# A change to a kernel

A Trainium2 kernel in Tile for eight cores. Each change is traced through the code before it is run; then its result is given, and at the end why.

## The inputs

From the reference program:

~~~python
D_MODEL = 2048
BATCH = 1
SEQ = 256
DEPTH = 2
HEAD_DIM = 128
N_HEADS_BRANCH = 4
BRANCH_WIDTH = N_HEADS_BRANCH * HEAD_DIM
N_BRANCHES = 4
MIX_WIDTH = N_BRANCHES * BRANCH_WIDTH
MLA_Q_RANK = 384
MLA_KV_RANK = 256
MLA_NOPE = 128
MLA_ROPE = 64
MLA_V = 128
ROPE_THETA = 10000.0
DILATED_PATTERNS = ((128, 1), (512, 4), (2048, 16))
IDX_HEADS = 16
IDX_DIM = 64
TOPK_MAX = 256
DIFF_QK_DIM = HEAD_DIM // 2
REL_BUCKETS = 32
REL_MAX_DIST = 2048
N_BIAS_HEADS = 3 * N_HEADS_BRANCH
Q_BLOCK = 128
NORM_EPS = 1e-6
NEG_INF = -1e30
IN_SPLITS = (
    ("a_cq", MLA_Q_RANK), ("a_ckv", MLA_KV_RANK), ("a_krope", MLA_ROPE),
    ("b_q", BRANCH_WIDTH), ("b_k", BRANCH_WIDTH), ("b_v", BRANCH_WIDTH),
    ("c_q", BRANCH_WIDTH), ("c_k", BRANCH_WIDTH), ("c_v", BRANCH_WIDTH),
    ("c_qidx", IDX_HEADS * IDX_DIM), ("c_kidx", IDX_DIM), ("c_widx", IDX_HEADS),
    ("d_q", BRANCH_WIDTH), ("d_k", BRANCH_WIDTH), ("d_v", BRANCH_WIDTH),
    ("gate", MIX_WIDTH),
)
def setup_float32(seed: int = 0) -> dict:
    key = jax.random.key(0)
    ks = jax.random.split(key, 20)
    f32 = jnp.float32
    def nrm(k, shape, s):
        return jax.random.normal(k, shape, f32) * s
    def gain(k, shape):
        return 1.0 + 0.05 * jax.random.normal(k, shape, f32)
    return {
        "x": nrm(ks[0], (BATCH, SEQ, D_MODEL), 1.0),
        "c": nrm(ks[1], (BATCH, D_MODEL), 1.0),
        "w_ada": nrm(ks[2], (DEPTH, D_MODEL, 3 * D_MODEL), 0.5 * D_MODEL ** -0.5),
        "b_ada": nrm(ks[3], (DEPTH, 3 * D_MODEL), 0.02),
        "g_pre": gain(ks[4], (DEPTH, D_MODEL)),
        "g_post": gain(ks[5], (DEPTH, D_MODEL)),
        "w_in": nrm(ks[6], (DEPTH, D_MODEL, IN_WIDTH), D_MODEL ** -0.5),
        "g_q_a": gain(ks[7], (DEPTH, MLA_Q_RANK)),
        "w_uq_a": nrm(ks[8], (DEPTH, MLA_Q_RANK, N_HEADS_BRANCH * (MLA_NOPE + MLA_ROPE)), MLA_Q_RANK ** -0.5),
        "g_kv_a": gain(ks[9], (DEPTH, MLA_KV_RANK)),
        "w_ukv_a": nrm(ks[10], (DEPTH, MLA_KV_RANK, N_HEADS_BRANCH * (MLA_NOPE + MLA_V)), MLA_KV_RANK ** -0.5),
        "lam_q1": nrm(ks[11], (DEPTH, DIFF_QK_DIM), 0.1),
        "lam_k1": nrm(ks[12], (DEPTH, DIFF_QK_DIM), 0.1),
        "lam_q2": nrm(ks[13], (DEPTH, DIFF_QK_DIM), 0.1),
        "lam_k2": nrm(ks[14], (DEPTH, DIFF_QK_DIM), 0.1),
        "g_sub_d": gain(ks[15], (DEPTH, HEAD_DIM)),
        "w_out": nrm(ks[16], (DEPTH, MIX_WIDTH, D_MODEL), MIX_WIDTH ** -0.5),
        "rel_bias": nrm(ks[17], (REL_BUCKETS, N_BIAS_HEADS), 0.5),
    }
def setup_float32(seed=0):
    import zlib
    import numpy as np
    out = dict(_drawn_inputs(seed))
    spreads = {}
    factors = {'g_q_a': 8.0,
     'g_kv_a': 6.258,
     'lam_q1': 3.455,
     'lam_k1': 3.439,
     'lam_q2': 4.1,
     'lam_k2': 4.663,
     'g_sub_d': 3.466}
    for name, (base, spread) in spreads.items():
        noise = np.random.default_rng([zlib.crc32(name.encode()), seed]).standard_normal(out[name].shape)
        drawn = base * np.exp(spread * noise) if base else spread * noise
        out[name] = __import__('jax').numpy.asarray(drawn.astype(out[name].dtype))
    for name, factor in factors.items():
        out[name] = (out[name] * factor).astype(out[name].dtype)
    return out
def setup_inputs():
    return {k: jnp.asarray(v).astype(jnp.bfloat16) for k, v in setup_float32(0).items()}
~~~

## The kernel

This version passes the check below. Parts that the changes do not touch are left out, as marked.

~~~python
import math
from contextlib import ExitStack
import ml_dtypes
import numpy as np
import concourse.bass as bass
from concourse import mybir
from concourse.kernels.custom_comms.operand import DstId, remote_transfer
from concourse.libnrt import PhysicalAddress, get_dma_mask_from_physical, logical_to_physical_core_id
BF = mybir.dt.bfloat16
F32 = mybir.dt.float32
ACT = mybir.ActivationFunctionType
ALU = mybir.AluOpType
AX = mybir.AxisListType
NEG = -1e30
EPS = 1e-6
GROUP = [list(range(8))]
AG = "R p f -> S p R f"
A2A = "R p S f -> S p R f"
def input_shard_spec():
    return {}
def _bucket(n):
    n = np.asarray(n)
    nf = np.maximum(n, 16).astype(np.float32)
    large = 16 + (np.log(nf / np.float32(16)) / np.float32(math.log(2048 / 16)) * np.float32(16)).astype(np.int32)
    large = np.minimum(large, 31)
    return np.where(n < 16, n, large)
def _consts():
# ... lines 28 to 33 left out
    mult = (n <= 128).astype(int) + (n % 4 == 0) + (n % 16 == 0)
    add = np.zeros((12, 512), np.float32)
# ... lines 36 to 45 left out
    pk[:, _bucket(n[ok]), 160 + t[ok]] = 1.0
    pk[:, 32:44, 160:672] = add
    for e in range(2):
        for g in range(2):
# ... lines 50 to 69 left out
    pf[6:8, :, 65] = s128
    return {"pk": pk.astype(bf), "pf": pf}
NPK = 1132
def kernel(tc, ins, outs):
    nc = tc.nc
    pid = nc.partition_id()
    C = {k: nc.inline_tensor(v, name="cst_" + k) for k, v in _consts().items()}
    E = mybir.EngineType
    with ExitStack() as es:
        W = es.enter_context(tc.sbuf_pool(name="wts", bufs=1))
        P = es.enter_context(tc.sbuf_pool(name="keep", bufs=1))
        T = es.enter_context(tc.sbuf_pool(name="tmp", bufs=1))
        psA = es.enter_context(tc.psum_pool(name="psA", bufs=3))
        psB = es.enter_context(tc.psum_pool(name="psB", bufs=5))
        gbd = nc.dram_tensor("gbias", (12, 33, 288), BF)
        bufs = {}
        def shared(name, shape, dt=BF):
            bufs[name] = P.tile(shape, dt, name=name)
# ... lines 88 to 92 left out
        for l in range(2):
# ... lines 94 to 98 left out
            ):
                key = f"{nm}_{l}"
                if l == 1 and nm in ("v", "k", "mM"):
                    bufs[key] = bufs[f"{nm}_0"]
                else:
                    shared(key, shp, dt)
                if nm == "h":
                    for hf in range(2):
                        bufs[f"h{'AB'[hf]}_{l}"] = bufs[key][:, hf]
                        names.append(f"h{'AB'[hf]}_{l}")
                    continue
                names.append(key)
        shared("xo", [128, 8, 512])
        names += ["xo0", "xo1"]
        uniq = {id(t): t for n, t in bufs.items() if n[:2] not in ("hA", "hB")}
        cc = es.enter_context(tc.collective(replica_groups=GROUP, shared_outs=[t[:] for t in uniq.values()], sems=len(names)))
        semof = dict(zip(names, cc.sems))
        es.enter_context(tc.manual_schedule(engines={E.PE, E.DVE, E.Activation, E.SP}))
        def flat(ap):
            return ap.rearrange("p a b c -> p a (b c)") if len(ap.shape) == 4 else ap
        def allgather(name, src):
            n = cc.remote_dma_broadcast_einops(flat(bufs[name][:]), src, remote_sem=semof[name], repeat=AG)
            cc.wait_inc(semof[name], n, acquire=[bufs[name][:]])
        def alltoall(name, src):
            n = cc.remote_dma_broadcast_einops(flat(bufs[name][:]), src, remote_sem=semof[name], rearrange=A2A)
            cc.wait_inc(semof[name], n, acquire=[bufs[name][:]])
        def mm_ps(name="mm"):
            return psA.tile([128, 512], F32, name=name, tag="mm")
        def sm_ps(name="sm", dt=F32):
            return psB.tile([128, 512 if dt == F32 else 1024], dt, name=name, tag="sm")
        mm = nc.tensor.matmul
        V, S = nc.vector, nc.scalar
        big_loads = []
        def dep(ins_, on, why):
            tc.add_manual_dep(ins_.ins, on.ins.name, mybir.DependencyInfo(mybir.DependencyClass.Sync, mybir.DependencyReason.DATA), reason=why)
        gate = {}
        def wload(out, in_):
            ins_ = nc.sync.dma_start(out=out, in_=in_)
            if len(big_loads) >= 6:
                dep(ins_, big_loads[-2], "load depth")
            if gate.get("on") is not None:
                dep(ins_, gate["on"], "load gate")
            gate["on"] = None
            big_loads.append(ins_)
        pid_pe = nc.tensor.snap(pid % 2)
        wada, win, wmisc, wout, wuq, wukv = {}, {}, {}, {}, {}, {}
        def load_ada(l, s, parts=(0, 1)):
            if 0 in parts:
                wada[l, s] = W.tile([128, 16, 256], BF, name=f"wada{l}{s}", tag=f"wada{s}")
            src = ins["w_ada"][l].rearrange("(k p) n -> p k n", p=128)
            for hf in parts:
                wload(wada[l, s][:, 8 * hf:8 * hf + 8, :], src[:, 8 * hf:8 * hf + 8, bass.ds(pid * 256 + s * 2048, 256)])
# ... lines 151 to 162 left out
        def load_misc(l):
            wmisc[l] = W.tile([128, 8, 256], BF, name=f"wmisc{l}", tag="wmisc")
            src = ins["w_in"][l].rearrange("(u k p) n -> p u k n", u=2, k=8)
            wload(wmisc[l][:], src[:, bass.ds(parity, 1), :, bass.ds(starts["m"], 256)].squeeze(1))
        def load_slot(l, s, parts=(0, 1)):
            if 0 in parts:
                win[l, s] = W.tile([128, 16, 256], BF, name=f"win{l}{s}", tag=f"win{s}")
            t = win[l, s]
            src = ins["w_in"][l].rearrange("(k p) n -> p k n", p=128)
            for u in parts:
                ks = slice(8 * u, 8 * u + 8)
                wload(t[:, ks, :], src[:, ks, bass.ds(starts[s], 256)])
        def load_out(l, parts=(0, 1)):
            if 0 in parts:
                wout[l] = W.tile([128, 16, 256], BF, name=f"wout{l}", tag="wout")
            src = ins["w_out"][l].rearrange("(k p) n -> p k n", p=128)
            for hf in parts:
                wload(wout[l][:, 8 * hf:8 * hf + 8, :], src[:, 8 * hf:8 * hf + 8, bass.ds(pid * 256, 256)])
        def load_uq(l):
            wuq[l] = W.tile([128, 3, 768], BF, name=f"wuq{l}", tag="wuq")
            wload(wuq[l][:], ins["w_uq_a"][l].rearrange("(k p) n -> p k n", p=128))
        def load_ukv(l):
            wukv[l] = W.tile([128, 2, 1024], BF, name=f"wukv{l}", tag="wukv")
            wload(wukv[l][:], ins["w_ukv_a"][l].rearrange("(k p) n -> p k n", p=128))
        ones = P.tile([128, 128], BF, name="ones")
        V.memset(ones[:], 1.0)
        epst = P.tile([128, 1], F32, name="epst")
        V.memset(epst[:], EPS)
        nhalf = P.tile([128, 1], F32, name="nhalf")
        V.memset(nhalf[:], -0.5)
        def warm(func):
            scr = T.tile([128, 1], F32, name="scr")
            S.activation(scr[:], epst[:], func)
        xown = T.tile([32, 2048], BF, name="xown", tag="big")
        nc.sync.dma_start(out=xown[:], in_=ins["x"][0, bass.ds(pid * 32, 32), :])
        pk = P.tile([128, NPK], BF, name="pk")
        nc.scalar.dma_start(out=pk[:, 0:160], in_=C["pk"][bass.ds(pid, 1), :, 0:160].squeeze(0))
        crow = T.tile([16, 128], BF, name="crow")
        nc.scalar.dma_start(out=crow[:], in_=ins["c"][0].rearrange("(a p) -> a p", p=128))
        load_ada(0, 0)
        warm(ACT.Sqrt)
        vrow = T.tile([74, 128], BF, name="vrow")
        nc.sync.dma_start(out=vrow[0:32, :], in_=ins["g_pre"].rearrange("l (a p) -> (l a) p", p=128))
# ... lines 206 to 208 left out
        brow = T.tile([96, 128], BF, name="brow")
# ... lines 210 to 212 left out
        pf = P.tile([128, 66], F32, name="pf")
        relb = P.tile([44, 12], BF, name="relb")
        lamv = T.tile([1, 4, 128], BF, name="lamv")
        gsub = P.tile([128, 256], F32, name="gsub")
        gsub0 = T.tile([1, 256], BF, name="gsub0")
        nc.sync.dma_start(out=relb[0:32, :], in_=ins["rel_bias"][:, :])
        for i, nm in enumerate(("lam_q1", "lam_k1", "lam_q2", "lam_k2")):
            nc.sync.dma_start(out=lamv[:, i, :], in_=ins[nm].rearrange("l d -> (l d)").unsqueeze(0))
        nc.sync.dma_start(out=gsub0[:], in_=ins["g_sub_d"].rearrange("l d -> (l d)").unsqueeze(0))
        nc.sync.dma_start(out=relb[32:44, :], in_=C["pk"][0, 32:44, 1120:1132])
        ident = pk[:, 0:128]
        delta = pk[:, 128:160]
        onehot = pk[0:44, 160:672]
        rep = pk[0:32, 672:800]
# ... lines 227 to 229 left out
        fill = P.tile([128, 512], BF, name="fill")
        V.memset(fill[:], 0.5)
        def busy(n):
            ps = sm_ps("busy")
            for _ in range(n):
                mm(ps[:, :], lhsT=ones[:], rhs=fill[:], start=True, stop=True)
        def over_k(v, k=16):
            return v.unsqueeze(1).to_broadcast([128, k, 32])
        def over_i(v, k=16):
            return v.unsqueeze(2).to_broadcast([128, k, 32])
        def ssq_mm(ps, sq, n, c0=0):
            for k in range(n):
                mm(ps[:, c0:c0 + 32], lhsT=ones[:], rhs=sq[:, k, :], start=(k == 0), stop=(k == n - 1))
        def inv_std(ps, parts, tag):
            w = 32 * len(parts)
            std = T.tile([128, w], F32, name="std_" + tag)
            for i, width in enumerate(parts):
                S.activation(std[:, 32 * i:32 * i + 32], ps[:, 32 * i:32 * i + 32], ACT.Sqrt, bias=epst[:, 0:1], scale=1.0 / width)
            inv = T.tile([128, w], F32, name="inv_" + tag)
            V.reciprocal(inv[:], std[:])
            return inv
        xps = sm_ps("xps", BF)
        for k in range(16):
            nc.tensor.transpose(xps[:, 32 * k:32 * k + 32], xown[:, 128 * k:128 * k + 128], ident[0:32, 0:32])
        xT = P.tile([128, 16, 32], F32, name="xT0")
        sqx = T.tile([128, 16, 32], BF, name="sqx", tag="a1")
        S.activation(sqx[:].rearrange("p a b -> p (a b)"), xps[:, 0:512], ACT.Square)
        V.tensor_copy(xT[:].rearrange("p a b -> p (a b)"), xps[:, 0:512])
        xss = sm_ps("xss")
        ssq_mm(xss, sqx, 16)
        inv = inv_std(xss, (2048.0,), "x")
        xr = T.tile([128, 16, 32], BF, name="hsend", tag="b1")
        for hf, nm in enumerate(("hA_0", "hB_0")):
            ks = slice(8 * hf, 8 * hf + 8)
            V.tensor_tensor(xr[:, ks], xT[:, ks], over_k(inv[:, 0:32], 8), ALU.mult)
            allgather(nm, xr[:, ks].rearrange("p a b -> p (a b)"))
        busy(4)
        cps = sm_ps("cps", BF)
        nc.tensor.transpose(cps[:, 0:16], crow[:, :], ident[0:16, 0:16])
        th = T.tile([128, 16], F32, name="th")
        S.activation(th[:], cps[:, 0:16], ACT.Tanh, scale=0.5)
        warm(ACT.Exp)
        sc2 = T.tile([128, 16], F32, name="sc2")
        V.scalar_tensor_tensor(sc2[:], th[:], 1.0, cps[:, 0:16], op0=ALU.add, op1=ALU.mult)
        silc = P.tile([128, 16], BF, name="silc")
        V.tensor_scalar(silc[:], sc2[:], 0.5, None, op0=ALU.mult)
        vT = P.tile([128, 224], F32, name="vT")
        gpre = [vT[:, 16 * l:16 + 16 * l] for l in range(2)]
# ... lines 278 to 281 left out
        def mod_gather(l, parts, name):
# ... lines 283 to 290 left out
            m0 = P.tile([128, n], F32, name="mh" + name)
            S.activation(m0[:], mps[0][:, 0:n], ACT.Copy)
            mt = P.tile([128, n], F32, name="ms" + name)
            ms_ = V.tensor_tensor(mt[:], m0[:], mps[1][:, 0:n], ALU.add)
            allgather(name, mt[:])
            return ms_
        amul, shift, gg = {}, {}, {}
        def make_pre(l, buf, off):
            a = P.tile([128, 8, 2], F32, name=f"amul{l}")
            sh = P.tile([128, 8, 2], F32, name=f"shift{l}")
            b = bada[:, l].rearrange("p s (r t) -> p s r t", t=2)
            V.tensor_tensor(sh[:], buf[:, :, off:off + 2], b[:, 0], ALU.add)
            V.scalar_tensor_tensor(a[:], buf[:, :, off + 2:off + 4], 1.0, b[:, 1], op0=ALU.add, op1=ALU.add)
            af = a[:].rearrange("p r t -> p (r t)")
            V.tensor_tensor(af, af, gpre[l], ALU.mult)
            amul[l], shift[l] = af, sh[:].rearrange("p r t -> p (r t)")
        def make_gate(l, buf, off):
            g = P.tile([128, 8, 2], F32, name=f"gg{l}")
            b = bada[:, l].rearrange("p s (r t) -> p s r t", t=2)
            V.tensor_tensor(g[:], buf[:, :, off:off + 2], b[:, 2], ALU.add)
            gf = g[:].rearrange("p r t -> p (r t)")
            V.tensor_tensor(gf, gf, gpost[l], ALU.mult)
            gg[l] = gf
        vps = sm_ps("vps", BF)
        nc.tensor.transpose(vps[:, 0:74], vrow[:, :], ident[0:74, 0:74])
        nc.tensor.transpose(vps[:, 128:224], brow[:, :], ident[0:96, 0:96])
        V.tensor_copy(vT[:, 0:74], vps[:, 0:74])
        V.tensor_copy(vT[:, 128:224], vps[:, 128:224])
# ... lines 319 to 323 left out
        load_slot(0, "k", (0,))
        busy(8)
        make_pre(0, bufs["modA"], 0)
        for k in range(16):
            v = bufs["h_0"][:, k // 8, :, k % 8, :]
            if k % 3 == 2:
                S.activation(v, v, ACT.Identity, bias=shift[0][:, k:k + 1], scale=amul[0][:, k:k + 1])
            else:
                V.tensor_scalar(v, v, amul[0][:, k:k + 1], shift[0][:, k:k + 1], op0=ALU.mult, op1=ALU.add)
        bias = P.tile([128, 3, 256], BF, name="bias")
        csq = P.tile([64, 2, 32], F32, name="csq")
        nlam = P.tile([128, 2], F32, name="nlam")
        def setup_lambda():
            lprod = T.tile([1, 2, 128], F32, name="lprod")
            V.tensor_tensor(lprod[:], lamv[:, 0:4:2, :], lamv[:, 1:4:2, :], ALU.mult)
            lsum = T.tile([1, 2, 2], F32, name="lsum")
            V.reduce_sum(lsum[:], lprod[:].rearrange("p a (l d) -> p a l d", l=2), axis=AX.X)
            lexp = T.tile([1, 2, 2], F32, name="lexp")
            S.activation(lexp[:], lsum[:], ACT.Exp)
            lrow = T.tile([1, 2], F32, name="lrow")
            V.tensor_tensor(lrow[:], lexp[:, 1, :], lexp[:, 0, :], ALU.subtract)
            lhl = T.tile([1, 2, 2], BF, name="lhl")
            V.tensor_copy(lhl[:, 0], lrow[:])
            V.tensor_tensor(lhl[:, 1], lrow[:], lhl[:, 0], ALU.subtract)
            warm(ACT.Sqrt)
            return lhl
        def setup_tables(lhl):
            lps = sm_ps("lps")
            for u in range(2):
                mm(lps[:, 0:2], lhsT=ones[0:1, :], rhs=lhl[:, u], start=(u == 0), stop=(u == 1))
            mm(lps[:, 256:512], lhsT=ones[0:1, :], rhs=gsub0[:], start=True, stop=True)
            for l in range(2):
                lam0 = 0.8 - 0.6 * math.exp(-0.3 * l)
                V.tensor_scalar(nlam[:, l:l + 1], lps[:, l:l + 1], -lam0, None, op0=ALU.add)
                c = slice(128 * l, 128 * l + 128)
                S.activation(gsub[:, c], lps[:, 256 + 128 * l:384 + 128 * l], ACT.Copy, scale=1.0 - lam0)
            bps = sm_ps("bps")
            mm(bps[0:12, :], lhsT=relb[:], rhs=onehot, start=True, stop=True)
            gtab = T.tile([12, 512], BF, name="gtab", tag="c1")
            S.activation(gtab[:], bps[0:12, :], ACT.Copy)
            return gtab
        def setup_rest(gtab, qev):
            V.tensor_scalar(csq[:], csk, 192 ** -0.5, None, op0=ALU.mult)
            gate["on"] = qev
            load_slot(0, "v", (1,))
            nc.sync.dma_start(out=gbd[:, 0:32, :], in_=gtab[:, bass.ds(224 - pid * 32, 288)].unsqueeze(1).to_broadcast([12, 32, 288]))
            load_uq(0)
            load_ukv(0)
            rows = gbd[:, :, :].rearrange("h i t -> h (i t)")[:, 31:31 + 32 * 287].rearrange("h (i f) -> h i f", f=287)
            for h in range(4):
                nc.sync.dma_start(out=bias[32 * h:32 * h + 32, :, :], in_=rows[h:12:4, :, 0:256].rearrange("b i f -> i b f"))
            load_slot(0, "g")
            load_out(0)
        def layer(l, early, late_loads, mods):
            B = lambda nm: bufs[f"{nm}_{l}"]
            def hT(k):
                return B("h")[:, k // 8, :, k % 8, :]
            def slot_mm(ps, s, t, k0=0, k1=16):
                r = [mm(ps[:, 0:256], lhsT=win[l, s][:, k, 128 * t:128 * t + 128], rhs=hT(k), start=(k == 0), stop=(k == 15))
                     for k in range(k0, k1)]
                return r[0]
            def si(ps, w=256):
                return ps[:, 0:w].rearrange("p (s i) -> p s i", s=8)
            q0 = mm_ps("q0")
            q1 = mm_ps("q1")
            first = slot_mm(q0, "q", 0, 0, 8)
            slot_mm(q1, "q", 1, 0, 8)
            if l == 1:
                early(first)
            else:
                lhl = setup_lambda()
            mp = [sm_ps("misc") for _ in range(2)]
# ... lines 396 to 399 left out
            sM = T.tile([128, 8, 2, 32], F32, name="sM", tag="t2")
            S.activation(sM[:, :, 0, :], si(mp[0]), ACT.Copy)
            sev = V.tensor_copy(sM[:, :, 1, :], si(mp[1]))
            alltoall(f"mM_{l}", sM[:].rearrange("p s t i -> p s (t i)"))
# ... lines 404 to 411 left out
            qsend = T.tile([128, 8, 2, 32], BF, name="qsend", tag="a1")
            V.tensor_scalar(qsend[:, :, 0, :], si(q0), pf[:, 64:65], None, op0=ALU.mult)
            sh_ = T.tile([128, 8, 32], F32, name="shcol")
            R = B("mM")[:].rearrange("p (c u) t i -> p c u (t i)", u=2)
            V.tensor_tensor(sh_[:].rearrange("p (c t) i -> p c (t i)", t=2), R[:, :, 0], R[:, :, 1], ALU.add)
            sqm = T.tile([128, 5, 32], BF, name="sqm")
            S.activation(sqm[:], sh_[:, 0:5], ACT.Square)
            qev = S.activation(qsend[:, :, 1, :], si(q1), ACT.Copy, scale=pf[:, 64:65])
            if l == 1:
                gate["on"] = qev
# ... lines 422 to 424 left out
            kx = T.tile([128, 32], BF, name="kx")
# ... lines 426 to 429 left out
            krh = T.tile([80, 32], BF, name="krh")
            V.tensor_copy(krh[0:64, :], sh_[0:64, 5, :])
            V.tensor_copy(krh[64:80, :], sh_[64:80, 6, :])
            krl = T.tile([64, 32], BF, name="krl")
            V.tensor_tensor(krl[:], sh_[0:64, 5, :], krh[0:64, :], ALU.subtract)
            ksend = T.tile([128, 2, 256], BF, name="ksend", tag="b1")
            k0 = mm_ps("k0")
            slot_mm(k0, "k", 0, 0, 8)
            mss = sm_ps("mss")
            ssq_mm(mss, sqm[:, 0:3], 3, 0)
            ssq_mm(mss, sqm[:, 3:5], 2, 32)
            rps = sm_ps("rps")
            mm(rps[0:64, 0:32], lhsT=rot, rhs=krh[0:64, :], start=True, stop=False)
# ... lines 443 to 447 left out
            wsel = T.tile([128, 4, 32], BF, name="wsel")
            V.tensor_tensor(wsel[:], rps[:, 128:256].rearrange("p (g i) -> p g i", g=4),
                            delta.unsqueeze(1).to_broadcast([128, 4, 32]), ALU.mult)
            ms = T.tile([128, 5, 32], BF, name="ms")
            kf = T.tile([64, 3, 32], F32, name="kf")
            V.tensor_tensor(kf[:, 0], sh_[0:64, 5, :], csk[:, 0], ALU.mult)
            V.tensor_tensor(kf[:, 1], rps[0:64, 0:32], csk[:, 1], ALU.mult)
            V.tensor_tensor(kf[:, 2], kf[:, 0], kf[:, 1], ALU.add)
            V.tensor_copy(ms[0:64, 2, :], kf[:, 2])
            V.tensor_tensor(ms[64:128, 2, :], kf[:, 2], ms[0:64, 2, :], ALU.subtract)
            cn = T.tile([128, 5, 32], F32, name="cn")
            for t in (3, 4, 0, 1, 2):
                gv = gkv[l][:, t - 3:t - 2] if t >= 3 else gq[l][:, t:t + 1]
                iv = minv[:, 32:64] if t >= 3 else minv[:, 0:32]
                V.scalar_tensor_tensor(cn[:, t], sh_[:, t], gv, iv, op0=ALU.mult, op1=ALU.mult)
                if t == 4:
                    V.tensor_copy(ms[:, 0:2], cn[:, 3:5])
                    V.tensor_tensor(ms[:, 3:5], cn[:, 3:5], ms[:, 0:2], ALU.subtract)
                    allgather(f"ky_{l}", ms[:].rearrange("p t i -> p (t i)"))
            ky = B("ky")
            chi = T.tile([128, 3, 32], BF, name="chi")
            clo = T.tile([128, 3, 32], BF, name="clo")
            V.tensor_copy(chi[:], cn[:, 0:3])
            V.tensor_tensor(clo[:], cn[:, 0:3], chi[:], ALU.subtract)
            slot_mm(k0, "k", 0, 8, 16)
            S.activation(ksend[:, 0, :], k0[:, 0:256], ACT.Copy, scale=pf[:, 65:66])
            qr_ = B("q")
            rl = [T.tile([128, 256], BF, name=f"rl{i}") for i in range(4)]
            sps = sm_ps("sps")
            mm(sps[0:32, 0:256], lhsT=ident[0:32, 0:32], rhs=cmask[0:32, :], start=True, stop=False)
            ge = ((0, 0), (1, 0), (0, 1), (1, 1))
            k1 = mm_ps("k1")
# ... lines 480 to 487 left out
            slot_mm(k1, "k", 1, 8, 16)
            kev = S.activation(ksend[:, 1, :], k1[:, 0:256], ACT.Copy, scale=pf[:, 65:66])
            if l == 1:
                gate["on"] = kev
# ... lines 492 to 497 left out
            sc0 = T.tile([32, 256], F32, name="sc0")
            scw = T.tile([32, 256], F32, name="scw")
            m8 = T.tile([32, 8], F32, name="m8")
            cmk = T.tile([32, 256], BF, name="cmk")
# ... lines 502 to 515 left out
            def step(n=1):
                for _ in range(n):
                    next(tk, None)
            step(2)
            vT_ = T.tile([128, 2, 256], BF, name="vT_", tag="a1")
# ... lines 521 to 534 left out
            qxh = T.tile([64, 128], BF, name="qxh")
            qxl = T.tile([64, 128], BF, name="qxl")
            S.activation(qxh[:], qrp[0:64, 0:128], ACT.Copy)
            qnh = T.tile([128, 128], BF, name="qnh")
            qnl = T.tile([128, 128], BF, name="qnl")
            S.activation(qnh[:], qnp[:, 0:128], ACT.Copy)
            step(6)
            V.tensor_tensor(qxl[:], qrp[0:64, 0:128], qxh[:], ALU.subtract)
            step()
            V.tensor_tensor(qnl[:], qnp[:, 0:128], qnh[:], ALU.subtract)
            step()
            wukT = T.tile([128, 4, 2, 128], BF, name="wukT", tag="t2")
            wtp = sm_ps("wtp", BF)
            for h in range(4):
                for lt in range(2):
                    c0 = (2 * h + lt) * 128
                    nc.tensor.transpose(wtp[:, c0:c0 + 128], wukv[l][:, lt, 256 * h:256 * h + 128], ident)
            S.activation(wukT[:].rearrange("p a b c -> p (a b c)"), wtp[:, 0:1024], ACT.Copy)
            slot_mm(v0, "v", 0, 8, 16)
            S.activation(vT_[:, 0, :], v0[:, 0:256], ACT.Copy)
            qro = sm_ps("qro")
            mm(qro[0:64, 0:128], lhsT=rot, rhs=qxh[:], start=True, stop=False)
# ... lines 557 to 565 left out
            qlh = T.tile([128, 256], BF, name="qlh")
            qll = T.tile([128, 256], BF, name="qll")
            S.activation(qlh[:], qlp[:, 0:256], ACT.Copy, scale=192 ** -0.5)
            ckc = T.tile([128, 2, 8, 32], BF, name="ckc", tag="b1")
            S.activation(ckc[:], ky[:, :, 0:2, :].rearrange("p r t i -> p t r i"), ACT.Copy)
            S.activation(vT_[:, 1, :], v1[:, 0:256], ACT.Copy)
            qf = T.tile([64, 3, 4, 32], F32, name="qf")
            hi4 = lambda ps: ps[0:64, 0:128].rearrange("p (h i) -> p h i", h=4)
            V.tensor_tensor(qf[:, 0], hi4(qrp), csq[:, 0, :].unsqueeze(1).to_broadcast([64, 4, 32]), ALU.mult)
            V.tensor_tensor(qf[:, 1], hi4(qro), csq[:, 1, :].unsqueeze(1).to_broadcast([64, 4, 32]), ALU.mult)
            step()
            V.tensor_tensor(qf[:, 2], qf[:, 0], qf[:, 1], ALU.add)
            step()
            qrh = T.tile([128, 128], BF, name="qrh")
            qrl = T.tile([64, 128], BF, name="qrl")
            qf2 = qf[:, 2].rearrange("p h i -> p (h i)")
            V.tensor_copy(qrh[0:64, :], qf2)
            V.tensor_copy(qrh[64:128, :], qf2)
            V.tensor_tensor(qrl[:], qf2, qrh[0:64, :], ALU.subtract)
            V.scalar_tensor_tensor(qll[:], qlp[:, 0:256], 192 ** -0.5, qlh[:], op0=ALU.mult, op1=ALU.subtract)
            step()
            def smax(ps, tag):
                nm = T.tile([128, 1], F32, name="nm" + tag)
                V.reduce_max(nm[:], ps[:, 0:256], axis=AX.X, negate=True)
                p = T.tile([128, 256], BF, name="p" + tag)
                sm = T.tile([128, 1], F32, name="sm" + tag)
                S.activation(p[:], ps[:, 0:256], ACT.Exp, bias=nm[:, 0:1], accum_out=sm[:, 0:1])
                return p, sm
            def recip(sm, tag):
                rs = T.tile([128, 1], F32, name="rs" + tag)
                V.reciprocal(rs[:], sm[:])
                return rs
            def normed(p, rs, tag, eng=V):
                pn = T.tile([128, 256], BF, name="pn" + tag)
                if eng is V:
                    V.tensor_scalar(pn[:], p[:], rs[:, 0:1], None, op0=ALU.mult)
                else:
                    S.activation(pn[:], p[:], ACT.Copy, scale=rs[:, 0:1])
                return pn
            def transposed(pn, tag):
                pt = sm_ps("pt" + tag, BF)
                for kt in range(2):
                    nc.tensor.transpose(pt[:, 128 * kt:128 * kt + 128], pn[:, 128 * kt:128 * kt + 128], ident)
                s = T.tile([128, 2, 128], BF, name="pT" + tag)
                S.activation(s[:].rearrange("p a b -> p (a b)"), pt[:, 0:256], ACT.Copy)
                return s
            kall = B("k")
            bq = T.tile([128, 2, 2, 32], BF, name="bq")
            V.tensor_copy(bq[:], kall[:, 6:8, :, bass.ds(pid * 32, 32)])
            vtp = sm_ps("vtp", BF)
            for tt in range(2):
                for t in range(2):
                    c0 = 256 * tt + 128 * t
                    nc.tensor.transpose(vtp[:, c0:c0 + 128], vT_[:, t, 128 * tt:128 * tt + 128], ident)
            vsend = T.tile([128, 512], BF, name="vsend", tag="c1")
            vev = S.activation(vsend[:], vtp[:, 0:512], ACT.Copy)
            allgather(f"v_{l}", vsend[:])
            vall = B("v")
            g0 = mm_ps("g0")
            slot_mm(g0, "g", 0, 0, 8)
            lgB = sm_ps("lgB")
            mm(lgB[:, 0:256], lhsT=ident, rhs=bias[:, 0, :], start=True, stop=False)
            for h in range(4):
                mm(lgB[32 * h:32 * h + 32, 0:256], lhsT=bq[:, h // 2, h % 2, :], rhs=kall[:, h // 2, h % 2, :], start=False, stop=True)
            lgD = []
            for s in range(2):
                ps = sm_ps(f"lgD{s}")
                mm(ps[:, 0:256], lhsT=ident, rhs=bias[:, 2, :], start=True, stop=False)
                for h in range(4):
                    mm(ps[32 * h:32 * h + 32, 0:256], lhsT=qr_[64 * s:64 * s + 64, 6 + h // 2, h % 2, :],
# ... lines 636 to 645 left out
            gsend = T.tile([128, 8, 2, 32], BF, name="gsend", tag="b1")
            tg = T.tile([128, 256], F32, name="tg0", tag="a1")
            S.activation(tg[:], g0[:, 0:256], ACT.Tanh, scale=0.5)
            rB = recip(smB, "B")
            pnB = normed(pB, rB, "B")
# ... lines 651 to 653 left out
            lr = T.tile([128, 1], F32, name="lr")
            V.tensor_tensor(lr[:], rD2[:], nlam[:, l:l + 1], ALU.mult)
            aD = T.tile([128, 256], BF, name="aD")
            V.scalar_tensor_tensor(aD[:], pD2[:], lr[:, 0:1], pn1[:], op0=ALU.mult, op1=ALU.add)
            V.scalar_tensor_tensor(gsend[:, :, 0, :], tg[:].rearrange("p (s i) -> p s i", s=8), 1.0, si(g0), op0=ALU.add, op1=ALU.mult)
            step(20)
            ckT = sm_ps("ckT", BF)
            for kt in range(2):
                for lt in range(2):
                    c0 = (2 * kt + lt) * 128
                    nc.tensor.transpose(ckT[:, c0:c0 + 128], ckc[:, lt, 4 * kt:4 * kt + 4, :].rearrange("p a b -> p (a b)"), ident)
            pTB = transposed(pnB, "B")
            pTD = transposed(aD, "D")
            ckN = T.tile([128, 2, 256], BF, name="ckN")
            S.activation(ckN[:].rearrange("p a b -> p (a b)"), ckT[:, 0:512], ACT.Copy)
            slot_mm(g1, "g", 1, 8, 16)
            late_loads()
            tg1 = T.tile([128, 256], F32, name="tg1", tag="c1")
            S.activation(tg1[:], g1[:, 0:256], ACT.Tanh, scale=0.5)
            lgA = sm_ps("lgA")
            mm(lgA[:, 0:256], lhsT=ident, rhs=cmask, start=True, stop=False)
            for lt in range(2):
                c = slice(128 * lt, 128 * lt + 128)
                mm(lgA[:, 0:256], lhsT=qlh[:, c], rhs=ky[:, :, lt, :], start=False, stop=False)
                mm(lgA[:, 0:256], lhsT=qlh[:, c], rhs=ky[:, :, 3 + lt, :], start=False, stop=False)
                mm(lgA[:, 0:256], lhsT=qll[:, c], rhs=ky[:, :, lt, :], start=False, stop=False)
            mm(lgA[:, 0:256], lhsT=qrh[:, :], rhs=ky[:, :, 2, :], start=False, stop=False)
            mm(lgA[:, 0:256], lhsT=qrl[:, :], rhs=ky[0:64, :, 2, :], start=False, stop=True)
            gev = V.scalar_tensor_tensor(gsend[:, :, 1, :], tg1[:].rearrange("p (s i) -> p s i", s=8), 1.0, si(g1), op0=ALU.add, op1=ALU.mult)
            if l == 1:
                gate["on"] = gev
# ... lines 685 to 688 left out
            def gated(b, o):
                mx = T.tile([128, 128], BF, name=f"mxs{b}")
                ev = V.scalar_tensor_tensor(mx[:], o, 0.5, gall[:, 128 * b:128 * b + 128], op0=ALU.mult, op1=ALU.mult)
                allgather(f"mx{b}_{l}", mx[:])
                return ev
            def pv(pT, r0, tag):
                o = sm_ps("o" + tag)
                for h in range(4):
                    for kt in range(2):
                        mm(o[:, 32 * h:32 * h + 32], lhsT=vall[:, r0 + h // 2, kt, 128 * (h % 2):128 * (h % 2) + 128],
                           rhs=pT[:, kt, 32 * h:32 * h + 32], start=(kt == 0), stop=(kt == 1))
                return o
            oD = sm_ps("oD")
            for h in range(4):
# ... lines 703 to 706 left out
            sqd = T.tile([128, 128], F32, name="sqd")
            ssd = T.tile([128, 1], F32, name="ssd")
            S.activation(sqd[:], oD[:, 0:128], ACT.Square, scale=128 ** -0.5, accum_out=ssd[:, 0:1])
            lgC = sm_ps("lgC")
            mm(lgC[:, 0:256], lhsT=ident, rhs=bias[:, 1, :], start=True, stop=False)
            mm(lgC[:, 0:256], lhsT=rep, rhs=cmk[:], start=False, stop=False)
            for h in range(4):
                mm(lgC[32 * h:32 * h + 32, 0:256], lhsT=qr_[:, h // 2, h % 2, :], rhs=kall[:, 2 + h // 2, h % 2, :], start=False, stop=True)
            busy(1)
            rA = recip(smA, "A")
            pnA = normed(pA, rA, "A")
            pC, smC = smax(lgC, "C")
            pTA = transposed(pnA, "A")
            busy(2)
            gated(1, oB[:, 0:128])
            rdd = T.tile([128, 1], F32, name="rdd")
            nc.gpsimd.tensor_tensor(ssd[:], ssd[:], epst[:], ALU.add)
            nc.gpsimd.tensor_tensor(rdd[:], ssd[:], nhalf[:], ALU.pow)
            od = T.tile([128, 128], BF, name="od")
            V.scalar_tensor_tensor(od[:], oD[:, 0:128], rdd[:, 0:1], gsub[:, 128 * l:128 * l + 128], op0=ALU.mult, op1=ALU.mult)
            odT = sm_ps("odT", BF)
            nc.tensor.transpose(odT[:, 0:128], od[:], ident)
            rC = recip(smC, "C")
            pnC = normed(pC, rC, "C")
            olp = sm_ps("olp")
            for lt in range(2):
                for kt in range(2):
                    mm(olp[:, 128 * lt:128 * lt + 128], lhsT=ckN[:, kt, 128 * lt:128 * lt + 128], rhs=pTA[:, kt, :],
                       start=(kt == 0), stop=(kt == 1))
            olat = T.tile([128, 2, 128], BF, name="olat")
            S.activation(olat[:].rearrange("p a b -> p (a b)"), olp[:, 0:256], ACT.Copy)
            gated(3, odT[:, 0:128])
            pTC = transposed(pnC, "C")
            oA = sm_ps("oA")
            for h in range(4):
                for lt in range(2):
                    mm(oA[:, 32 * h:32 * h + 32], lhsT=wukv[l][:, lt, 256 * h + 128:256 * h + 256],
                       rhs=olat[:, lt, 32 * h:32 * h + 32], start=(lt == 0), stop=(lt == 1))
            warm(ACT.Sqrt)
            gated(0, oA[:, 0:128])
            oC = pv(pTC, 2, "C")
            cev = gated(2, oC[:, 0:128])
            if l == 0:
                late_loads2(cev)
            yps = [mm_ps("yps") for _ in range(2)]
            def y_mm(b, first=False, last=False):
                for t in range(2):
                    for h in range(4):
                        mm(yps[t][:, 0:256], lhsT=wout[l][:, 4 * b + h, 128 * t:128 * t + 128], rhs=B(f"mx{b}")[:, :, h, :],
                           start=(first and h == 0), stop=(last and h == 3))
            y_mm(1, first=True)
            y_mm(3)
            mod_gather(l, (2,), ("modB", "modD")[l])
            y_mm(0)
            y_mm(2, last=True)
            ysend = T.tile([128, 8, 2, 32], BF, name="ysend", tag="b1")
            S.activation(ysend[:, :, 0, :], si(yps[0]), ACT.Copy)
            yev = V.tensor_copy(ysend[:, :, 1, :], si(yps[1]))
            if l == 0:
                late_loads3(yev)
            alltoall(f"y_{l}", ysend[:].rearrange("p s t i -> p s (t i)"))
            mods()
            yT = B("y")[:].rearrange("p r t i -> p (r t) i")
            sqy = T.tile([128, 16, 32], BF, name="sqy", tag="a1")
            S.activation(sqy[:, 0:8], yT[:, 0:8], ACT.Square)
            V.tensor_tensor(sqy[:, 8:16], yT[:, 8:16], yT[:, 8:16], ALU.mult)
            z = T.tile([128, 16, 32], F32, name="z", tag="big")
            V.tensor_tensor(z[:], yT, over_i(gg[l]), ALU.mult)
            yss = sm_ps("yss")
            ssq_mm(yss, sqy, 16)
            busy(6 if l == 0 else 0)
            yinv = inv_std(yss, (2048.0,), "x")
            z2 = T.tile([128, 16, 32], F32, name="z2", tag="t2")
            return z, yinv, z2
        def halves():
            return (slice(0, 8), slice(8, 16))
        def late_loads():
            load_ada(0, 2)
            load_ada(1, 0, (0,))
        def late_loads2(on):
            gate["on"] = on
            load_ada(1, 0, (1,))
            load_ada(1, 1)
        def late_loads3(on):
            gate["on"] = on
            load_slot(1, "q")
            load_misc(1)
            load_uq(1)
        def loads_1(first):
            gate["on"] = first
            load_slot(1, "k")
        def mods0():
            mod_gather(1, (0, 1), "modC")
            make_gate(0, bufs["modB"], 0)
        def mods1():
            make_gate(1, bufs["modD"], 0)
        z, yinv, z2 = layer(0, lambda f: None, late_loads, mods0)
        x1 = P.tile([128, 16, 32], F32, name="xT1")
        sq1 = T.tile([128, 16, 32], BF, name="sqx", tag="a1")
        for ks in halves():
            V.tensor_tensor(z2[:, ks], z[:, ks], over_k(yinv[:, 0:32], 8), ALU.mult)
            V.tensor_tensor(x1[:, ks], xT[:, ks], z2[:, ks], ALU.add)
            S.activation(sq1[:, ks], x1[:, ks], ACT.Square)
        make_pre(1, bufs["modC"], 0)
        xss1 = sm_ps("xss1")
        ssq_mm(xss1, sq1, 16)
        busy(10)
        xa = T.tile([128, 16, 32], F32, name="xa", tag="big")
        V.tensor_tensor(xa[:], x1[:], over_i(amul[1]), ALU.mult)
        inv1 = inv_std(xss1, (2048.0,), "x")
        xb = T.tile([128, 16, 32], F32, name="z2", tag="t2")
        hs = T.tile([128, 16, 32], BF, name="hsend", tag="b1")
        for hf, nm in enumerate(("hA_1", "hB_1")):
            ks = slice(8 * hf, 8 * hf + 8)
            V.tensor_tensor(xb[:, ks], xa[:, ks], over_k(inv1[:, 0:32], 8), ALU.mult)
            V.tensor_tensor(hs[:, ks], xb[:, ks], over_i(shift[1][:, ks], 8), ALU.add)
            allgather(nm, hs[:, ks, :].rearrange("p a b -> p (a b)"))
        z, yinv, z2 = layer(1, loads_1, lambda: None, mods1)
        xo = T.tile([128, 16, 32], BF, name="xob", tag="b1")
        ops = sm_ps("ops", BF)
        xos = bufs["xo"][:, 0, :]
        for ks in halves():
            V.tensor_tensor(z2[:, ks], z[:, ks], over_k(yinv[:, 0:32], 8), ALU.mult)
            V.tensor_tensor(xo[:, ks], x1[:, ks], z2[:, ks], ALU.add)
            for k in range(ks.start, ks.stop):
                qd = k // 4
                nc.tensor.transpose(ops[32 * qd:32 * qd + 32, 128 * (k % 4):128 * (k % 4) + 128], xo[:, k, :], ident)
            hp = slice(8 * ks.start, 8 * ks.start + 64)
            S.activation(xos[hp, :], ops[hp, 0:512], ACT.Copy)
        for arm in tc.SwitchCoreId([E.Pool, E.SP], n=256):
            rank = arm.logical % 8
            home = logical_to_physical_core_id(arm.logical - rank, arm.node_id_4 & 1, trn_type="TRN2")
            to = PhysicalAddress.from_phys(home)
            for u in range(2):
                hp = slice(64 * u, 64 * u + 64)
                sem = semof[f"xo{u}"]
                if rank:
                    mask = get_dma_mask_from_physical(int(arm) % 128, home)
                    cc.remote_dma_fused([remote_transfer(
                        dst_ids=[DstId(rid=to.rid, pnc=to.pnc)], dma_engine_mask=mask, remote_sem=sem.sem,
                        src=xos[hp, :], dst=bufs["xo"][hp, rank, :])])
                    continue
                n = 0
                for r in range(1, 8):
                    src = logical_to_physical_core_id(arm.logical + r, arm.node_id_4 & 1, trn_type="TRN2")
                    n += bin(get_dma_mask_from_physical(src, home)).count("1")
                cc.wait_inc(sem, n, acquire=[bufs["xo"][hp, :, :]])
                for qd in (2 * u, 2 * u + 1):
                    nc.sync.dma_start(out=outs[0][0, :, 512 * qd:512 * qd + 512].rearrange("(r i) c -> i r c", r=8),
                                      in_=bufs["xo"][32 * qd:32 * qd + 32, :, :])
~~~

## The check

Each version is built for the chip and then run in the instruction-level simulator with its race detector on. The run must end, and the outputs must be finite and agree with the reference within bounds. A version can fail by a data race, a semaphore race, a deadlock, NaN or inf, wrong values, a read of memory that it has not written, or a refusal by the build. The simulator fills memory that was never written with NaN and refuses most reads of bytes that still belong to an earlier tile. Tile gives a tile its slot at its first write; tiles of one tag take their slots in the order in which the code first writes them, while other ready work may be reordered; a deadlock over slots is found when the kernel is built.

## Change 1, to the kernel above

~~~diff
--- before.py
+++ after.py
@@ -770,11 +770,13 @@
             sqy = T.tile([128, 16, 32], BF, name="sqy", tag="a1")
             S.activation(sqy[:, 0:8], yT[:, 0:8], ACT.Square)
             V.tensor_tensor(sqy[:, 8:16], yT[:, 8:16], yT[:, 8:16], ALU.mult)
+            if l == 1:
+                return yT, sqy
             z = T.tile([128, 16, 32], F32, name="z", tag="big")
             V.tensor_tensor(z[:], yT, over_i(gg[l]), ALU.mult)
             yss = sm_ps("yss")
             ssq_mm(yss, sqy, 16)
-            busy(6 if l == 0 else 0)
+            busy(6)
             yinv = inv_std(yss, (2048.0,), "x")
             z2 = T.tile([128, 16, 32], F32, name="z2", tag="t2")
             return z, yinv, z2
@@ -810,7 +812,9 @@
         make_pre(1, bufs["modC"], 0)
         xss1 = sm_ps("xss1")
         ssq_mm(xss1, sq1, 16)
-        busy(10)
+        x1h = T.tile([128, 16, 32], BF, name="x1h", tag="c1")
+        S.activation(x1h[:], x1[:], ACT.Copy)
+        busy(2)
         xa = T.tile([128, 16, 32], F32, name="xa", tag="big")
         V.tensor_tensor(xa[:], x1[:], over_i(amul[1]), ALU.mult)
         inv1 = inv_std(xss1, (2048.0,), "x")
@@ -821,18 +825,34 @@
             V.tensor_tensor(xb[:, ks], xa[:, ks], over_k(inv1[:, 0:32], 8), ALU.mult)
             V.tensor_tensor(hs[:, ks], xb[:, ks], over_i(shift[1][:, ks], 8), ALU.add)
             allgather(nm, hs[:, ks, :].rearrange("p a b -> p (a b)"))
-        z, yinv, z2 = layer(1, loads_1, lambda: None, mods1)
-        xo = T.tile([128, 16, 32], BF, name="xob", tag="b1")
+        x1l = T.tile([128, 16, 32], BF, name="x1l", tag="a1")
+        V.tensor_tensor(x1l[:], x1[:], x1h[:], ALU.subtract)
+        x1p = sm_ps("x1p")
+        for k in range(16):
+            qd = k // 4
+            for u in (x1h, x1l):
+                mm(x1p[32 * qd:32 * qd + 32, 128 * (k % 4):128 * (k % 4) + 128], lhsT=u[:, k, :], rhs=ident, start=(u is x1h), stop=(u is x1l))
+        x1t = P.tile([128, 512], F32, name="x1t")
+        S.activation(x1t[:], x1p[:, :], ACT.Copy)
+        yT, sqy = layer(1, loads_1, lambda: None, mods1)
+        yss = sm_ps("yss")
+        for k in range(16):
+            mm(yss[:, 0:1], lhsT=sqy[:, k, :].unsqueeze(1).to_broadcast([128, 4, 32]), rhs=ones[:, 0:1], start=(k == 0), stop=(k == 15))
+        zb = T.tile([128, 16, 32], BF, name="zb", tag="b1")
         ops = sm_ps("ops", BF)
-        xos = bufs["xo"][:, 0, :]
         for ks in halves():
-            V.tensor_tensor(z2[:, ks], z[:, ks], over_k(yinv[:, 0:32], 8), ALU.mult)
-            V.tensor_tensor(xo[:, ks], x1[:, ks], z2[:, ks], ALU.add)
+            V.tensor_tensor(zb[:, ks], yT[:, ks], over_i(gg[1][:, ks], 8), ALU.mult)
             for k in range(ks.start, ks.stop):
                 qd = k // 4
-                nc.tensor.transpose(ops[32 * qd:32 * qd + 32, 128 * (k % 4):128 * (k % 4) + 128], xo[:, k, :], ident)
-            hp = slice(8 * ks.start, 8 * ks.start + 64)
-            S.activation(xos[hp, :], ops[hp, 0:512], ACT.Copy)
+                nc.tensor.transpose(ops[32 * qd:32 * qd + 32, 128 * (k % 4):128 * (k % 4) + 128], zb[:, k, :], ident)
+        ystd = T.tile([128, 1], F32, name="ystd")
+        S.activation(ystd[:], yss[:, 0:1], ACT.Sqrt, bias=epst[:, 0:1], scale=1.0 / 2048.0)
+        yinv = T.tile([128, 1], F32, name="yinv")
+        V.reciprocal(yinv[:], ystd[:])
+        xos = bufs["xo"][:, 0, :]
+        for u in range(2):
+            hp = slice(64 * u, 64 * u + 64)
+            V.scalar_tensor_tensor(xos[hp, :], ops[hp, 0:512], yinv[hp, 0:1], x1t[hp, :], op0=ALU.mult, op1=ALU.add)
         for arm in tc.SwitchCoreId([E.Pool, E.SP], n=256):
             rank = arm.logical % 8
             home = logical_to_physical_core_id(arm.logical - rank, arm.node_id_4 & 1, trn_type="TRN2")
~~~

### Trace

1. The hunks in order.
 - `layer`: for `l == 1` it returns `yT, sqy` before `z`, `yss`, `yinv`, `z2` exist; `busy(6)` is now reached only for layer 0.
 - Between the layers: `x1h` (tag `c1`), a ScalarE copy, `busy(10)` becomes `busy(2)`.
 - Before layer 1: `x1l` (tag `a1`), 32 matmuls into `x1p` (tag `sm`), a copy to `x1t` (pool `keep`, 2048 bytes per partition).
 - After layer 1: `yss` as a column [128,1], `zb` (tag `b1`), transposes into `ops`, `ystd`, `yinv`, and a VectorE write of `xos` in two halves.
 No semaphore or collective call is altered.

2. Early return. Layer 1 has already run `mods()`, so `make_gate(1, ...)` has set `gg[1]`, and both halves of `sqy` are written by the ScalarE Square and the VectorE multiply. Do any names go missing? The caller unpacks `yT, sqy` and no longer uses `z` or `z2` after layer 1; layer 0 still unpacks three values. `busy(6)` gives layer 0 the same count as before, and layer 1 formerly got `busy(0)`. No wait for another buffer goes with the removed instructions: `y_1` is still acquired in `alltoall`.

3. Slot of `x1h`. It is 16·32·2 = 1024 bytes, equal to `gtab`, `vsend` (512·2) and `tg1` (256·4), so tag `c1` does not grow. Its predecessor is layer 0's `tg1`, whose last reader is the `gev` instruction, long before. Its readers are the `x1l` subtraction and the `x1p` matmuls. The next tile of the tag is layer 1's `vsend`, written after `kall` is used, behind those readers in code order. No cycle.

4. Slot of `x1l`. Tag `a1` runs: layer 0 `sqy`, then `sq1`, then `x1l`, then layer 1 `qsend`. `sq1` is read by `ssq_mm(xss1, sq1, 16)`, already earlier on PE than the `x1p` loop. `qsend` is written by `V.tensor_scalar(qsend[:, :, 0, :], si(q0), ...)`, after the `x1p` matmuls on PE, which precede `q0`. Could a cross-engine loop form? PE's `x1p` waits on VectorE `x1l`; `x1l` waits on ScalarE `x1h` and follows the `hs` writes; those wait on `inv1`, which needs `xss1`, earlier on PE. `x1t` on ScalarE waits on PE. Every arrow points backwards in code order, so no deadlock.

5. `x1p` values. For k = 0, qd = 0: output partitions 0–31, columns 0–127; `lhsT=x1h[:,0,:]` is [128,32], `rhs=ident` is [128,128], giving the [32,128] transpose. `start=(u is x1h)` opens and `x1l` adds with `stop`. For k = 1 the start clears the bits of that bank and quadrant, columns 128–255 written. Does it damage k = 0? The Trainium skill's PSUM page says a first matmul clears bits, not data, and k = 0's pair is already finished. k = 7 goes to quadrant 1, columns 384–511; k = 15 goes to quadrant 3, partitions 96–127, columns 384–511. All 128 × 512 elements are written: one full 2 KiB bank. The two-part bf16 sum keeps about 16 bits of `x1`.

6. PSUM slots. `psA` has 3 and `psB` has 5, together all 8 banks. `x1p` adds one turn to the rotation of `sm`. Its only reader is `S.activation(x1t[:], x1p[:, :], ACT.Copy)`, placed before layer 1, so it holds no bank across the layer. `busy(2)` allocates one tile as `busy(10)` did. At the end `yss` and `ops` take two more, after layer 1's tiles have been read.

7. SBUF space. Growth is `x1t` 2048 bytes plus two small columns; `zb` and `x1l` match the 1024-byte tiles of `b1` and `a1`. The total cannot be formed from the printed lines, and the growth is small.

8. `yss` shape. `lhsT=sqy[:, k, :].unsqueeze(1).to_broadcast([128, 4, 32])` gives 128 stationary columns, with partition taken from dim 0, then steps 0 and 1. Output `yss[:, 0:1]` has 128 partitions and one column, `rhs=ones[:, 0:1]` has K = 128, N = 1. Is a step of 0 in a stationary operand illegal? The skill's SBUF page describes an operand as a start address with step and count pairs, and says later dims are element steps along the partition; nothing there excludes 0. The weight-load page's step range for fast load, -1,023 to 1,024, contains 0. How codegen treats a two-dim weight pattern is not stated, so this stays a residual risk. Value: row 32g + i is the sum over k and d of the squares of token i. Start at k = 0, stop at k = 15, one group, full.

9. Does that row match? `ops` and `x1t` put token i at partition 32·qd + i, so `yinv[hp, 0:1]` is the right per-partition scalar for every quadrant.

10. `zb`. `yT[:, ks]` is [128,8,32] and `over_i(gg[1][:, ks], 8)` broadcasts to the same shape. `b1`'s previous tile is layer 1's `ysend`, read by the `alltoall`, and the acquired `y_1` comes later; the tile's release still depends on that send. Transposes write bf16 into the bf16 `ops` tile: 128 even contiguous elements at a 4-byte start each. The scale by `yinv` commutes with the transpose, as it depends on the token only. Rounding `zb` to bf16 costs about 2^-9 relative, comparable with the bf16 output.

11. Final write. `V.scalar_tensor_tensor(xos[hp, :], ops[hp, 0:512], yinv[hp, 0:1], x1t[hp, :], ...)` has one PSUM tensor and one SBUF tensor, so the two-PSUM-input limit is not met. For u = 0 all operands start at partition 0, for u = 1 at 64. Result is `ops·yinv + x1t`, which is x1 plus the normalized gated y. The write is to `xo` slot 0, while remote cores write slots 1–7; the remote sends read the same `xos[hp, :]` as before. Is the VectorE read of `ops` ordered with PE? It depends on the tile that all 16 transposes wrote, and Tile generates the semaphore; the `yinv` read-after-write on VectorE is tracked likewise.

12. Weighing. No step leaves an unordered access, a missing writer, a wrong index or a slot cycle. The riskiest new access is the broadcast stationary operand of `yss`: its 4 × 32 columns match the 128 output rows, and `yss[:, 0:1]` is closed by `start=(k == 0), stop=(k == 15)`. The build's acceptance of that pattern is the main doubt. The forecast is that the version passes.

Verdict before the run: it passes the check (chance of passing: 85 in 100).

### Result

The version was refused by the build.

~~~text
AssertionError: matmul: the stationary operand (lhsT) lowers to [[512, 128], [0, 4], [1, 32]], which must be a [K, M] pattern with exactly one free dimension (got 3 dims including the partition dim); slice or rearrange lhsT so its free dims merge (the compiler back end: "RHS AP can only have one free dimension")
~~~

## Trying a fix

The message refuses a stationary operand lowered to [[512, 128], [0, 4], [1, 32]]: 128 partitions at a row of 16·32 = 512 elements, then two free dims. Only `lhsT=sqy[:, k, :].unsqueeze(1).to_broadcast([128, 4, 32])`, added for `yss`, has that form. Step 0 four times and step 1 thirty-two times cannot merge into one [M] dim. Step 8 tested the step of 0 but left the two-dim weight pattern as a residual risk. A repair must repeat the 32 token sums at all four quadrants, as `yinv[hp, 0:1]` requires, with one free dim per weight load. Repeating at the output needs no copy: for each quadrant the plain `sqy[:, k, :]` writes `yss[32 * g:32 * g + 32, 0:1]`. No other printed `lhsT` is broadcast; `x1p` uses plain `u[:, k, :]`.

~~~diff
--- before.py
+++ after.py
@@ -837,6 +837,7 @@
         yT, sqy = layer(1, loads_1, lambda: None, mods1)
         yss = sm_ps("yss")
-        for k in range(16):
-            mm(yss[:, 0:1], lhsT=sqy[:, k, :].unsqueeze(1).to_broadcast([128, 4, 32]), rhs=ones[:, 0:1], start=(k == 0), stop=(k == 15))
+        for g in range(4):
+            for k in range(16):
+                mm(yss[32 * g:32 * g + 32, 0:1], lhsT=sqy[:, k, :], rhs=ones[:, 0:1], start=(k == 0), stop=(k == 15))
         zb = T.tile([128, 16, 32], BF, name="zb", tag="b1")
         ops = sm_ps("ops", BF)
~~~

Each `lhsT` is now [128, 32] with one free dim, the form `x1p` already uses. Four groups of 16 matmuls fill all 128 rows of `yss[:, 0:1]`; each start clears bits only in its own quadrant, and earlier groups are finished anyway. No tile is added. The first refusal stopped the build early, so SBUF space for the 2048 bytes of `x1t`, or a fault in the final VectorE write, could still show; both seem unlikely. Chance of passing: 86 in 100.

The patched version passed the check.

The run confirms that the build accepts a plain `sqy[:, k, :]` as stationary operand and that the outputs are right; the patched version was not run on a chip. The patch cures the fault for the check and adds no order. It keeps the whole change, `yss` column included, and gives up the single group: 64 matmuls now stand where 16 stood. The worry over the space for `x1t` did not come true.

## Why change 1 failed

The rule that decides comes from the build's message: a stationary operand must be a [K, M] pattern whose free dimensions merge into one. A merge of the repeat with the token dimension would need an outer step of 32, and a repeat has step 0. Before the change the sums went through `ssq_mm`, where `lhsT=ones[:]` was stationary and `sq[:, k, :]` was the moving operand, so nothing was repeated in a weight load.

On a chip. The build refuses this version, so no program exists and nothing reaches a chip.

The trace in hindsight. Step 8 fell short. It met the operand, wrote "nothing there excludes 0", and left "How codegen treats a two-dim weight pattern" as a residual risk. It tested the step's value, while the rule concerns the number of free dimensions left after merging. The operand description it cited and the step range for fast weight load were used only to judge the step. The fast-weight-load constraints on the Trainium skill's TensorE page speak of a single step, the elements between columns, which already hinted at one dimension.

In the printed kernel the stationary operands whose shape is printed have one free dimension after merging, such as `ones[:]` and `bq[:, h // 2, h % 2, :]`, while moving operands such as `ky[:, :, lt, :]` keep two. That contrast marked the new operand as the unproven one. Step 12 named this doubt and still forecast a pass.

Step 9's row mapping stands, and the patched version relies on it.

To carry over. When a change puts a broadcast or multi-dimensional view into `lhsT`, write out its [step, count] pairs and check that the free dimensions merge into one; a moving operand with two free dimensions gives no licence for the stationary one.
